# A change to a kernel

A Trainium2 kernel in Tile for eight cores. Each change is traced through the code before it is run; then its result is given, and at the end why.

## The inputs

From the reference program:

~~~python
D_MODEL = 1024
BATCH = 1
SEQ = 512
DEPTH = 2
CHUNK = 64
D_MIX = D_MODEL
D_CONV = D_MIX // 2
D_POOL = D_MIX - D_CONV
CONV_HEADS = 8
CONV_WIDTH = 31
POOL_WINDOWS = (2, 4, 8, 16)
N_POOL_GROUPS = len(POOL_WINDOWS)
POOL_GROUP = D_POOL // N_POOL_GROUPS
D_IN = 2 * D_CONV + D_POOL
PEER_HEADS = 8
N_KEYS = 128
N_EXPERTS = N_KEYS * N_KEYS
D_KEY = 256
D_HALF = D_KEY // 2
PEER_TOPK = 16
PEER_BLOCK = 128
EPS = 1e-6
kernel_name = "hybrid_conv_pool_peer_encoder"
_drawn_inputs = setup_float32
def setup_float32(seed: int = 0) -> dict:
    key = jax.random.key(0)
    ks = jax.random.split(key, 24)
    f32 = jnp.float32
    D = D_MODEL
    def nrm(k, shape, scale):
        return jax.random.normal(k, shape, f32) * scale
    return {
        "x": nrm(ks[0], (BATCH, SEQ, D), 1.0),
        "c": nrm(ks[1], (BATCH, D), 1.0),
        "w_ada": nrm(ks[2], (DEPTH, D, 6 * D), 0.5 * D ** -0.5),
        "b_ada": nrm(ks[3], (DEPTH, 6 * D), 0.02),
        "norm1_g": 1.0 + nrm(ks[4], (DEPTH, D), 0.05),
        "norm2_g": 1.0 + nrm(ks[5], (DEPTH, D), 0.05),
        "w_in": nrm(ks[6], (DEPTH, D, D_IN), D ** -0.5),
        "w_out": nrm(ks[7], (DEPTH, D_MIX, D), D_MIX ** -0.5),
        "conv_w": nrm(ks[8], (DEPTH, CONV_WIDTH, D_CONV), CONV_WIDTH ** -0.5),
        "conv_b": nrm(ks[9], (DEPTH, D_CONV), 0.02),
        "conv_ln_g": 1.0 + nrm(ks[10], (DEPTH, D_CONV), 0.05),
        "conv_ln_b": nrm(ks[11], (DEPTH, D_CONV), 0.02),
        "pool_w": nrm(ks[12], (DEPTH, N_POOL_GROUPS, POOL_GROUP, POOL_GROUP), POOL_GROUP ** -0.5),
        "pool_b": nrm(ks[13], (DEPTH, N_POOL_GROUPS, POOL_GROUP), 0.02),
        "pool_scale": 1.0 + nrm(ks[14], (DEPTH, D_POOL), 0.1),
        "peer_wq": nrm(ks[15], (DEPTH, D, PEER_HEADS * D_KEY), D ** -0.5),
        "peer_keys": nrm(ks[16], (DEPTH, PEER_HEADS, 2, N_KEYS, D_HALF), D_HALF ** -0.5),
        "peer_u": nrm(ks[17], (DEPTH, N_EXPERTS, D), D ** -0.5),
        "peer_v": nrm(ks[18], (DEPTH, N_EXPERTS, D), (PEER_HEADS * PEER_TOPK) ** -0.5),
        "final_g": 1.0 + nrm(ks[19], (D,), 0.05),
    }
def setup_float32(seed=0):
    import zlib
    import numpy as np
    out = dict(_drawn_inputs(seed))
    spreads = {}
    factors = {'norm1_g': 3.355,
     'norm2_g': 8.0,
     'conv_b': 8.0,
     'conv_ln_g': 5.498,
     'conv_ln_b': 8.0,
     'pool_b': 8.0,
     'peer_wq': 2.858,
     'peer_keys': 2.828,
     'peer_u': 3.158,
     'peer_v': 2.842}
    for name, (base, spread) in spreads.items():
        noise = np.random.default_rng([zlib.crc32(name.encode()), seed]).standard_normal(out[name].shape)
        drawn = base * np.exp(spread * noise) if base else spread * noise
        out[name] = __import__('jax').numpy.asarray(drawn.astype(out[name].dtype))
    for name, factor in factors.items():
        out[name] = (out[name] * factor).astype(out[name].dtype)
    return out
def setup_inputs():
    return {k: jnp.asarray(v).astype(jnp.bfloat16) for k, v in setup_float32(0).items()}
~~~

## The kernel

This version passes the check below. Lines that stand in the diff are not repeated here, as marked.

~~~python
import numpy as np
import concourse.bass as bass
from concourse import mybir
from concourse.kernels.custom_comms.mesh import tile_mesh_allgather_device, tile_mesh_alltoall_device
AF = mybir.ActivationFunctionType
ALU = mybir.AluOpType
AX = mybir.AxisListType
F32 = mybir.dt.float32
BF = mybir.dt.bfloat16
F16 = mybir.dt.float16
U32 = mybir.dt.uint32
I32 = mybir.dt.int32
GROUPS = [list(range(8))]
EPS = 1e-6
CORES = ("core_a", "core_b", "hbm")
def input_shard_spec():
    return {
        "x": (None, CORES, None),
        "w_ada": (None, None, CORES),
        "b_ada": (None, CORES),
        "conv_w": (None, None, CORES),
        "conv_b": (None, CORES),
        "pool_w": (None, ("core_a", "core_b"), None, "hbm"),
        "pool_b": (None, ("core_a", "core_b"), "hbm"),
        "pool_scale": (None, CORES),
        "peer_u": (None, CORES, None),
        "peer_v": (None, CORES, None),
    }
def _core_table():
    t = np.zeros((8, 128, 24), np.float32)
    for r in range(8):
        g = r // 2
        w = 2 << g
        t[r, :, 0:4] = [1.0, float(g >= 1), float(g >= 2), float(g >= 3)]
        t[r, :, 4] = 1.0 / w
        t[r, :, 8:24] = 1.0 / np.minimum(np.arange(16) + 1.0, float(w))
    return t.reshape(8 * 128, 24)
def kernel(tc, ins, outs):
    nc = tc.nc
    V, S, P, T = nc.vector, nc.scalar, nc.gpsimd, nc.tensor
    out = outs[0]
    with tc.sbuf_pool(name="sb", bufs=1) as sb, tc.psum_pool(name="ps", bufs=1) as ps:
        def st(shape, dt, name, tag=None, bufs=None):
            kw = {}
            if tag is not None:
                kw["tag"] = tag
            if bufs is not None:
                kw["bufs"] = bufs
            return sb.tile(shape, dt, name=name, **kw)
        def pt(shape, dt, name, tag, bufs):
            return ps.tile(shape, dt, name=name, tag=tag, bufs=bufs)
        def gather(o, i, pat="R p f -> S p R f"):
            tile_mesh_allgather_device(tc, o, i, pat, replica_groups=GROUPS)
        def a2a(o, i):
            tile_mesh_alltoall_device(tc, o, i, replica_groups=GROUPS)
# ... lines 56 to 78 stand in the diff
            for h in range(2):
                w = st([128, 4, 768], BF, f"wada{l}{h}", tag="u", bufs=3)
                pace(w[0:1, 0, 0:1], src)
# ... lines 82 to 87 stand in the diff
        P.iota(iotaf[:], pattern=[[1, 128]], base=0, channel_multiplier=-1, allow_small_or_imprecise_dtypes=True)
        idb = st([128, 128], BF, "idb")
        V.tensor_scalar(out=idb[:], in0=iotaf[:], scalar1=0.0, scalar2=None, op0=ALU.is_equal)
        idh = st([128, 128], F16, "idh")
        V.tensor_scalar(out=idh[:], in0=iotaf[:], scalar1=0.0, scalar2=None, op0=ALU.is_equal)
        id2 = st([128, 64], BF, "id2")
        V.tensor_tensor(out=id2[:], in0=idb[:, 0:64], in1=idb[:, 64:128], op=ALU.add)
        ones = st([128, 128], F32, "ones")
        V.memset(ones[:], 1.0 / 1024)
# ... lines 97 to 120 stand in the diff
        mods = {}
        def make_mod(l):
            mp = pt([128, 512], F32, f"mp{l}", "pM", 2)
            for cb in range(6):
                for k in range(8):
                    T.matmul(mp[:, 2 * cb:2 * cb + 2], lhsT=wada[l][k // 4][:, k % 4, 128 * cb:128 * cb + 128], rhs=condb[:, k, :], start=(k == 0), stop=(k == 7))
            mpc = st([128, 12], F32, f"mpc{l}")
            V.tensor_copy(out=mpc[:], in_=mp[:, 0:12])
# ... lines 129 to 143 stand in the diff
            w = {}
            w["wi"] = st([128, 8, 256], BF, f"wi{l}", tag="oh", bufs=3)
            src = ins["w_in"][l]
# ... lines 147 to 156 stand in the diff
            T.transpose(cps[:, 0:32], w["cw"][:], idb[0:32, 0:32])
            cwt = st([128, 32], BF, f"cwt{l}", tag="cwt", bufs=2)
            V.tensor_scalar(out=cwt[:], in0=cps[:, 0:32], scalar1=0.5, scalar2=None, op0=ALU.mult)
            dg = st([128, 31, 64], BF, f"dg{l}", tag="oh", bufs=3)
            P.tensor_tensor(out=dg[:], in0=id2[:].unsqueeze(1).broadcast_to([128, 31, 64]), in1=cwt[:, 0:31].unsqueeze(2).broadcast_to([128, 31, 64]), op=ALU.mult)
            w["dg"] = dg
            return w
        def load_wo(l, src=None):
            wo = st([128, 8, 1024], BF, f"wo{l}", tag="wo", bufs=1)
            pace(wo[0:1, 0, 0:1], src)
            pace(wo[64:65, 0, 0:1], src)
            nc.sync.dma_start(out=wo[0:64, :, :], in_=ins["w_out"][l, 0:512, :].rearrange("(r p) n -> p r n", p=64))
            nc.sync.dma_start(out=wo[64:128, :, :], in_=ins["w_out"][l, 512:1024, :].rearrange("(r p) n -> p r n", p=64))
            return wo
        def load_wq(l, src=None):
            ts = []
            for j in range(8):
                w = st([128, 2048], BF, f"wq{l}{j}", tag="wv", bufs=8)
                pace(w[0:1, 0:1], src)
                nc.sync.dma_start(out=w[:], in_=ins["peer_wq"][l, 128 * j:128 * j + 128, :])
                ts.append(w)
            return ts
        def load_v(l):
            ts = []
            for j in range(8):
                w = st([128, 2, 1024], BF, f"v{l}{j}", tag="wv", bufs=8)
                nc.sync.dma_start(out=w[:], in_=ins["peer_v"][l, 256 * j:256 * j + 256, :].rearrange("(q p) d -> p q d", p=128))
                ts.append(w)
            return ts
        uts = {0: [], 1: []}
        def load_u(l, j, src=None):
            w = st([128, 4, 1024], BF, f"u{l}{j}", tag="u", bufs=3)
# ... lines 189 to 204 stand in the diff
            nc.sync.dma_start(out=kn[:], in_=ins["peer_keys"][l].rearrange("h p k d -> k (h p) d"))
            kt = st([128, 16, 128], BF, f"kt{l}", tag="kt", bufs=1)
            for h in range(2):
                kp = pt([128, 1024], BF, f"kp{l}{h}", "pT", 1)
                for j in range(8):
                    T.transpose(kp[:, 128 * j:128 * j + 128], kn[:, 8 * h + j, :], idb[:])
                V.tensor_copy(out=kt[:, 8 * h:8 * h + 8, :].rearrange("p a b -> p (a b)"), in_=kp[:])
            return kt
        def rsqrt(v, name):
            n = v.shape[0]
            def f(nm, dt=F32):
                return st([n, 64], dt, f"{nm}{name}", tag=nm, bufs=1)
# ... lines 217 to 228 stand in the diff
            S.activation(sq[:], x[:], AF.Square)
            rp = pt([128, 512], F32, f"rp{name}", "pM", 2)
# ... lines 231 to 248 stand in the diff
            for nm, t in (("hi", hi), ("lo", lo)):
                g = st([128, 8, 512], F16, f"hg{nm}{l}", tag="r8", bufs=3)
# ... lines 251 to 262 stand in the diff
            V.scalar_tensor_tensor(out=u[:], in0=th[:], scalar=1.0, in1=zc[0:64, :], op0=ALU.add, op1=ALU.mult)
            V.tensor_copy(out=upad[0:64, 30:542], in_=u[:])
# ... lines 265 to 271 stand in the diff
            for t_ in (zp, sA, sB):
                P.memset(t_[:, 0:16], 0.0)
            S.activation(zp[:, 16:528], zq[:], AF.Copy)
            cur = zp
            for i, dst in enumerate((sA, sB, sA, sB)):
                sh = 1 << i
                V.scalar_tensor_tensor(out=dst[:, 16:528], in0=cur[:, 16 - sh:528 - sh], scalar=coret[:, i:i + 1], in1=cur[:, 16:528], op0=ALU.mult, op1=ALU.add)
                cur = dst
            pf = st([128, 512], F32, f"pf{l}", tag="m", bufs=6)
            V.scalar_tensor_tensor(out=pf[:], in0=cur[:, 16:528], scalar=coret[:, 4:5], in1=zp[:, 16:528], op0=ALU.mult, op1=ALU.subtract)
            V.tensor_tensor(out=pf[:, 0:16], in0=cur[:, 16:32], in1=coret[:, 8:24], op=ALU.mult)
            V.tensor_tensor(out=pf[:, 0:16], in0=pf[:, 0:16], in1=zp[:, 16:32], op=ALU.subtract)
            ph = st([128, 512], F16, f"ph{l}", tag="ph", bufs=2)
            V.tensor_copy(out=ph[:], in_=pf[:])
            pl = st([128, 512], F16, f"pl{l}", tag="ph", bufs=2)
            V.tensor_tensor(out=pl[:], in0=pf[:], in1=ph[:], op=ALU.subtract)
            pp = pt([128, 512], F32, f"pp{l}", "pV", 2)
            T.matmul(pp[64:128, :], lhsT=w["pw"][:], rhs=ph[:], start=True, stop=False)
            T.matmul(pp[64:128, :], lhsT=w["pw"][:], rhs=pl[:], start=False, stop=True)
            ys = st([128, 8, 64], F32, f"ys{l}", tag="ysm", bufs=1)
            S.activation(ys[0:64].rearrange("p a b -> p (a b)"), cv[:], AF.Identity, bias=vec[0:64, R_CB + l:R_CB + l + 1])
            ps2 = st([128, 2], F32, f"ps2{l}")
            V.tensor_scalar(out=ps2[64:128, 0:1], in0=vec[64:128, R_PS + l:R_PS + l + 1], scalar1=2.0, scalar2=None, op0=ALU.mult)
            V.tensor_scalar(out=ys[64:128].rearrange("p a b -> p (a b)"), in0=pp[64:128, :], scalar1=vec[64:128, R_PB + l:R_PB + l + 1], scalar2=ps2[64:128, 0:1], op0=ALU.add, op1=ALU.mult)
# ... lines 296 to 311 stand in the diff
            V.tensor_tensor(out=yc[:], in0=yc[:], in1=bc(vec[0:64, R_LB + 8 * l:R_LB + 8 * l + 8]), op=ALU.add)
            th2 = st([64, 8, 64], F32, f"th2{l}", tag="m", bufs=6)
            S.activation(th2[:], yc[:], AF.Tanh, scale=0.5)
            V.scalar_tensor_tensor(out=yr[0:64].rearrange("p a b -> p (a b)"), in0=th2[:].rearrange("p a b -> p (a b)"), scalar=1.0, in1=yc[:].rearrange("p a b -> p (a b)"), op0=ALU.add, op1=ALU.mult)
            yh = st([128, 8, 64], F16, f"yh{l}", tag="hi", bufs=1)
            V.tensor_copy(out=yh[:], in_=yr[:])
            yl = st([128, 8, 64], F16, f"yl{l}", tag="lo", bufs=1)
            V.tensor_tensor(out=yl[:], in0=yr[:], in1=yh[:], op=ALU.subtract)
            mx = pt([128, 512], F32, f"mx{l}", "pA", 2)
# ... lines 321 to 332 stand in the diff
            gather(hg[:], hi[:])
            on_h2(hg[0:1, 0, 0:1])
            qs = []
            for g in range(2):
                qp = pt([128, 512], F32, f"qp{l}{g}", "pM", 2)
                for j in range(8):
                    c0 = 128 * (8 * g + j)
                    for i, t in enumerate((hi, lo)):
                        for b in range(8):
                            T.matmul(qp[:, 64 * j:64 * j + 64], lhsT=wq[b][:, c0:c0 + 128], rhs=t[:, 64 * b:64 * b + 64], start=(i == 0 and b == 0), stop=(i == 1 and b == 7))
                qh = st([128, 8, 64], F16, f"qh{l}{g}", tag="qh", bufs=2)
                S.activation(qh[:].rearrange("p a b -> p (a b)"), qp[:], AF.Copy)
                ql = st([128, 8, 64], F16, f"ql{l}{g}", tag="ql", bufs=2)
                V.tensor_tensor(out=ql[:].rearrange("p a b -> p (a b)"), in0=qp[:], in1=qh[:].rearrange("p a b -> p (a b)"), op=ALU.subtract)
# ... lines 347 to 353 stand in the diff
                    for p in range(2):
# ... lines 355 to 360 stand in the diff
                    s2 = st([128, 128], F32, f"s2{l}{c}{r}", tag="s2", bufs=2)
                    V.max(out=tv[:, r, 0:8], in_=sp[:, r, :])
                    V.max_index(out=ti[:, r, 0:8], in_max=tv[:, r, 0:8], in_values=sp[:, r, :])
                    V.match_replace(out=s2[:], in_to_replace=tv[:, r, 0:8], in_values=sp[:, r, :], imm_value=-3.0e38)
                    V.max(out=tv[:, r, 8:16], in_=s2[:])
                    V.max_index(out=ti[:, r, 8:16], in_max=tv[:, r, 8:16], in_values=s2[:])
                tif = st([128, 4, 16], F16, f"tif{l}{c}", tag="tif", bufs=2)
                V.tensor_copy(out=tif[:], in_=ti[:])
                comb = st([128, 2, 16, 16], F32, f"cb{l}{c}", tag="cb", bufs=1)
                tvv = tv[:].rearrange("q (h p) k -> q h p k", p=2)
                for h2 in range(2):
                    V.tensor_tensor(out=comb[:, h2], in0=tv[:, 2 * h2, :].unsqueeze(2).broadcast_to([128, 16, 16]), in1=tv[:, 2 * h2 + 1, :].unsqueeze(1).broadcast_to([128, 16, 16]), op=ALU.add)
                bv = st([128, 2, 16], F32, f"bv{l}{c}", tag="bv", bufs=2)
                bj = st([128, 2, 16], U32, f"bj{l}{c}", tag="bj", bufs=2)
                for h2 in range(2):
                    cf = comb[:, h2].rearrange("q a b -> q (a b)")
                    c2 = st([128, 256], F32, f"c2{l}{c}{h2}", tag="c2", bufs=2)
                    V.max(out=bv[:, h2, 0:8], in_=cf)
                    V.max_index(out=bj[:, h2, 0:8], in_max=bv[:, h2, 0:8], in_values=cf)
                    V.match_replace(out=c2[:], in_to_replace=bv[:, h2, 0:8], in_values=cf, imm_value=-3.0e38)
                    V.max(out=bv[:, h2, 8:16], in_=c2[:])
                    V.max_index(out=bj[:, h2, 8:16], in_max=bv[:, h2, 8:16], in_values=c2[:])
# ... lines 383 to 391 stand in the diff
                abf = st([128, 2, 2, 16], F16, f"abf{l}{c}", tag="abf", bufs=2)
                V.tensor_copy(out=abf[:], in_=ab[:])
                pk = st([128, 3, 2, 16], F32, f"pk{l}{c}", tag="pk", bufs=2)
                for p in range(2):
                    e1 = st([128, 2, 16, 16], F16, f"e1{l}{c}{p}", tag="e1", bufs=2)
                    for h2 in range(2):
# ... lines 398 to 408 stand in the diff
                    def pb(j):
                        return pqh[:, j, 16 * h:16 * h + 16].unsqueeze(1).broadcast_to([128, 128, 16])
                    oh1 = st([128, 128, 16], F16, f"oh1{l}{c}{h}", tag="oh", bufs=3)
                    V.tensor_tensor(out=oh1[:], in0=iotae[:], in1=pb(0), op=ALU.is_equal)
                    V.tensor_tensor(out=oh1[:], in0=oh1[:], in1=pb(2), op=ALU.mult)
                    oh2 = st([128, 128, 16], F16, f"oh2{l}{c}{h}", tag="oh", bufs=3)
                    V.tensor_tensor(out=oh2[:], in0=iotae[:], in1=pb(1), op=ALU.is_equal)
                    for q in range(4):
# ... lines 417 to 423 stand in the diff
                a2a(g[:].rearrange("p r i t -> p r (i t)"), gs[:])
                return g
            aw = st([128, 16, 2, 8, 32], F16, f"aw{l}", tag="wo", bufs=1)
            def a_tile(e):
                ap = pt([128, 512], F32, f"ap{l}{e}", "pA", 2)
# ... lines 429 to 494 stand in the diff
        ob = st([128, 8, 64], BF, "ob", tag="hi", bufs=1)
        V.tensor_tensor(out=ob[:], in0=t[:], in1=bc(vec[:, R_FG:R_FG + 8]), op=ALU.mult)
        op = pt([128, 1024], BF, "op", "pT", 1)
        for b in range(8):
            h = b // 4
            T.transpose(op[64 * h:64 * h + 64, 128 * (b % 4):128 * (b % 4) + 128], ob[:, b, :], idb[:])
        os_ = st([128, 512], BF, "os_", tag="lo", bufs=1)
        V.tensor_copy(out=os_[:], in_=op[:, 0:512])
        og = st([128, 8, 512], BF, "og", tag="r8", bufs=3)
        gather(og[:], os_[:])
        for h in range(2):
            nc.sync.dma_start(out=out[0, :, 512 * h:512 * h + 512].rearrange("(r t) n -> t r n", t=64), in_=og[64 * h:64 * h + 64])
~~~

## The check

Each version is built for the chip and then run in the instruction-level simulator with its race detector on. The run must end, and the outputs must be finite and agree with the reference within bounds. A version can fail by a data race, a semaphore race, a deadlock, NaN or inf, wrong values, a read of memory that it has not written, or a refusal by the build. The simulator fills memory that was never written with NaN and refuses most reads of bytes that still belong to an earlier tile. Tile gives a tile its slot at its first write; tiles of one tag take their slots in the order in which the code first writes them, while other ready work may be reordered; a deadlock over slots is found when the kernel is built.

## Change 1, to the kernel above

~~~diff
--- before.py
+++ after.py
@@ -56,23 +56,22 @@
         def pace(tile_, src):
             if src is not None:
                 P.tensor_copy(out=tile_, in_=src)
+        def after(a, b):
+            info = mybir.DependencyInfo(mybir.DependencyClass.NoSync, mybir.DependencyReason.DATA)
+            tc.add_manual_dep(a.ins, b.ins.name, info, reason="order")
         table = nc.inline_tensor(_core_table())
         pid = nc.sync.partition_id()
+        rowa = st([64, 128], BF, "rowa")
         rows = st([128, 128], BF, "rows")
+        R_C, R_B, R_N1 = 0, 8, 32
+        R_N2, R_FG, R_LG, R_LB, R_CB, R_PB, R_PS = 0, 16, 32, 48, 64, 66, 68
+        V.memset(rowa[:], 0.0)
         V.memset(rows[:], 0.0)
-        R_N1, R_N2, R_FG, R_B, R_C, R_LG, R_LB, R_CB, R_PB, R_PS = 0, 16, 32, 40, 52, 60, 76, 92, 94, 96
         xin = st([64, 1024], BF, "xin", tag="m", bufs=6)
-        nc.sync.dma_start(out=rows[R_C:R_C + 8, :], in_=ins["c"].rearrange("o (b p) -> (o b) p", p=128))
-        nc.sync.dma_start(out=rows[R_B:R_B + 12, :], in_=ins["b_ada"].rearrange("l (b p) -> (l b) p", p=128))
-        nc.scalar.dma_start(out=rows[R_N1:R_N1 + 16, :], in_=ins["norm1_g"].rearrange("l (b p) -> (l b) p", p=128))
-        nc.scalar.dma_start(out=rows[R_N2:R_N2 + 16, :], in_=ins["norm2_g"].rearrange("l (b p) -> (l b) p", p=128))
-        nc.scalar.dma_start(out=rows[R_FG:R_FG + 8, :], in_=ins["final_g"].rearrange("(b p) -> b p", p=128))
-        nc.scalar.dma_start(out=rows[R_LG:R_LG + 16, 0:64], in_=ins["conv_ln_g"].rearrange("l (b p) -> (l b) p", p=64))
-        nc.scalar.dma_start(out=rows[R_LB:R_LB + 16, 0:64], in_=ins["conv_ln_b"].rearrange("l (b p) -> (l b) p", p=64))
-        nc.scalar.dma_start(out=rows[R_CB:R_CB + 2, 0:64], in_=ins["conv_b"][:, :])
-        nc.scalar.dma_start(out=rows[R_PB:R_PB + 2, 64:128], in_=ins["pool_b"].rearrange("l g p -> l (g p)"))
-        nc.scalar.dma_start(out=rows[R_PS:R_PS + 2, 64:128], in_=ins["pool_scale"][:, :])
-        nc.sync.dma_start(out=xin[:], in_=ins["x"][0])
+        nc.sync.dma_start(out=rowa[R_C:R_C + 8, :], in_=ins["c"].rearrange("o (b p) -> (o b) p", p=128))
+        nc.scalar.dma_start(out=xin[:], in_=ins["x"][0])
+        nc.sync.dma_start(out=rowa[R_B:R_B + 12, :], in_=ins["b_ada"].rearrange("l (b p) -> (l b) p", p=128))
+        nc.scalar.dma_start(out=rowa[R_N1:R_N1 + 16, :], in_=ins["norm1_g"].rearrange("l (b p) -> (l b) p", p=128))
         wada = {}
         def load_wada(l, src=None):
             wada[l] = []
@@ -82,6 +81,19 @@
                 nc.sync.dma_start(out=w[:], in_=ins["w_ada"][l, 512 * h:512 * h + 512, :].rearrange("(k p) n -> p k n", p=128))
                 wada[l].append(w)
         load_wada(0)
+        cws = {}
+        for l in range(2):
+            cws[l] = st([32, 128], BF, f"cw{l}")
+            V.memset(cws[l][:], 0.0)
+            nc.scalar.dma_start(out=cws[l][0:31, 0:64], in_=ins["conv_w"][l])
+            nc.scalar.dma_start(out=cws[l][0:31, 64:128], in_=ins["conv_w"][l])
+        nc.scalar.dma_start(out=rows[R_N2:R_N2 + 16, :], in_=ins["norm2_g"].rearrange("l (b p) -> (l b) p", p=128))
+        nc.scalar.dma_start(out=rows[R_FG:R_FG + 8, :], in_=ins["final_g"].rearrange("(b p) -> b p", p=128))
+        nc.scalar.dma_start(out=rows[R_LG:R_LG + 16, 0:64], in_=ins["conv_ln_g"].rearrange("l (b p) -> (l b) p", p=64))
+        nc.scalar.dma_start(out=rows[R_LB:R_LB + 16, 0:64], in_=ins["conv_ln_b"].rearrange("l (b p) -> (l b) p", p=64))
+        nc.scalar.dma_start(out=rows[R_CB:R_CB + 2, 0:64], in_=ins["conv_b"][:, :])
+        nc.scalar.dma_start(out=rows[R_PB:R_PB + 2, 64:128], in_=ins["pool_b"].rearrange("l g p -> l (g p)"))
+        nc.scalar.dma_start(out=rows[R_PS:R_PS + 2, 64:128], in_=ins["pool_scale"][:, :])
         coret = st([128, 24], F32, "coret")
         nc.sync.dma_start(out=coret[:], in_=table[bass.ds(pid * 128, 128), :])
         iotaf = st([128, 128], F32, "iotaf", tag="m", bufs=6)
@@ -97,24 +109,28 @@
         ones5 = st([64, 64], F32, "ones5")
         V.memset(ones5[:], 1.0 / 512)
         iotae = st([128, 128, 16], F16, "iotae")
-        P.iota(iotae[:], pattern=[[1, 128], [0, 16]], base=0, channel_multiplier=0, allow_small_or_imprecise_dtypes=True)
         iotak = st([128, 16, 16], F16, "iotak")
         P.iota(iotak[:], pattern=[[1, 16], [0, 16]], base=0, channel_multiplier=0, allow_small_or_imprecise_dtypes=True)
         upad = st([128, 542], F16, "upad")
         V.memset(upad[:, 0:30], 0.0)
-        vps = pt([128, 1024], BF, "vps", "pT", 1)
-        T.transpose(vps[:, 0:128], rows[:], idb[:])
-        vec = st([128, 128], F32, "vec")
-        V.tensor_copy(out=vec[:], in_=vps[:, 0:128])
         xps = pt([128, 1024], BF, "xps", "pT", 1)
         for b in range(8):
             T.transpose(xps[:, 64 * b:64 * b + 64], xin[:, 128 * b:128 * b + 128], idb[0:64, 0:64])
         xT = st([128, 8, 64], F32, "xT0", tag="x", bufs=3)
         V.tensor_copy(out=xT[:].rearrange("p a b -> p (a b)"), in_=xps[:, 0:512])
+        vps = pt([128, 512], BF, "vps", "pG", 1)
+        T.transpose(vps[:, 0:64], rowa[:], idb[0:64, 0:64])
+        veca = st([128, 64], F32, "veca")
+        V.tensor_copy(out=veca[:], in_=vps[:, 0:64])
+        vec = st([128, 128], F32, "vec")
+        def late_vecs():
+            vp2 = pt([128, 512], BF, "vp2", "pG", 1)
+            T.transpose(vp2[:, 0:128], rows[:], idb[:])
+            V.tensor_copy(out=vec[:], in_=vp2[:, 0:128])
         cth = st([128, 8], F32, "cth")
-        S.activation(cth[:], vec[:, R_C:R_C + 8], AF.Tanh, scale=0.5)
+        S.activation(cth[:], veca[:, R_C:R_C + 8], AF.Tanh, scale=0.5)
         cond = st([128, 8], F32, "cond")
-        V.scalar_tensor_tensor(out=cond[:], in0=cth[:], scalar=1.0, in1=vec[:, R_C:R_C + 8], op0=ALU.add, op1=ALU.mult)
+        V.scalar_tensor_tensor(out=cond[:], in0=cth[:], scalar=1.0, in1=veca[:, R_C:R_C + 8], op0=ALU.add, op1=ALU.mult)
         condb = st([128, 8, 2], F16, "condb")
         V.tensor_copy(out=condb[:, :, 0], in_=cond[:])
         V.tensor_tensor(out=condb[:, :, 1], in0=cond[:], in1=condb[:, :, 0], op=ALU.subtract)
@@ -129,15 +145,20 @@
             m6 = st([128, 6], F32, f"m6{l}")
             mv = mpc[:].rearrange("p (a b) -> p a b", b=2)
             V.tensor_tensor(out=m6[:], in0=mv[:, :, 0], in1=mv[:, :, 1], op=ALU.add)
-            V.scalar_tensor_tensor(out=m6[:], in0=m6[:], scalar=0.5, in1=vec[:, R_B + 6 * l:R_B + 6 * l + 6], op0=ALU.mult, op1=ALU.add)
+            V.scalar_tensor_tensor(out=m6[:], in0=m6[:], scalar=0.5, in1=veca[:, R_B + 6 * l:R_B + 6 * l + 6], op0=ALU.mult, op1=ALU.add)
             mg = st([128, 8, 6], F32, f"mg{l}")
             gather(mg[:], m6[:])
-            m = st([128, 48], F32, f"mod{l}")
-            V.tensor_copy(out=m[:], in_=mg[:].rearrange("p a b -> p (a b)"))
-            V.scalar_tensor_tensor(out=m[:, 8:16], in0=m[:, 8:16], scalar=1.0, in1=vec[:, R_N1 + 8 * l:R_N1 + 8 * l + 8], op0=ALU.add, op1=ALU.mult)
-            V.scalar_tensor_tensor(out=m[:, 32:40], in0=m[:, 32:40], scalar=1.0, in1=vec[:, R_N2 + 8 * l:R_N2 + 8 * l + 8], op0=ALU.add, op1=ALU.mult)
-            V.tensor_scalar(out=m[:, 16:24], in0=m[:, 16:24], scalar1=0.5, scalar2=None, op0=ALU.mult)
-            mods[l] = m
+            mods[l] = m = st([128, 48], F32, f"mod{l}")
+            src = mg[:].rearrange("p a b -> p (a b)")
+            V.scalar_tensor_tensor(out=m[:, 8:16], in0=src[:, 8:16], scalar=1.0, in1=veca[:, R_N1 + 8 * l:R_N1 + 8 * l + 8], op0=ALU.add, op1=ALU.mult)
+            V.tensor_copy(out=m[:, 0:8], in_=src[:, 0:8])
+            return src
+        def finish_mod(l, src):
+            m = mods[l]
+            V.tensor_copy(out=m[:, 24:32], in_=src[:, 24:32])
+            V.tensor_copy(out=m[:, 40:48], in_=src[:, 40:48])
+            V.scalar_tensor_tensor(out=m[:, 32:40], in0=src[:, 32:40], scalar=1.0, in1=vec[:, R_N2 + 8 * l:R_N2 + 8 * l + 8], op0=ALU.add, op1=ALU.mult)
+            V.tensor_scalar(out=m[:, 16:24], in0=src[:, 16:24], scalar1=0.5, scalar2=None, op0=ALU.mult)
         def bc(ap):
             return ap.unsqueeze(2).broadcast_to([ap.shape[0], ap.shape[1], 64])
         def load_mix(l):
@@ -147,10 +168,7 @@
             nc.sync.dma_start(out=w["wi"][:, :, 0:64], in_=src[:, bass.ds(pid * 64, 64)].rearrange("(k p) n -> p k n", p=128))
             nc.sync.dma_start(out=w["wi"][:, :, 64:128], in_=src[:, bass.ds(pid * 64 + 512, 64)].rearrange("(k p) n -> p k n", p=128))
             nc.sync.dma_start(out=w["wi"][:, :, 128:256], in_=src[:, bass.ds((pid // 2) * 128 + 1024, 128)].rearrange("(k p) n -> p k n", p=128))
-            w["cw"] = st([32, 128], BF, f"cw{l}", tag="cw", bufs=2)
-            P.memset(w["cw"][:], 0.0)
-            nc.sync.dma_start(out=w["cw"][0:31, 0:64], in_=ins["conv_w"][l])
-            nc.sync.dma_start(out=w["cw"][0:31, 64:128], in_=ins["conv_w"][l])
+            w["cw"] = cws[l]
             w["pw"] = st([128, 64], BF, f"pw{l}", tag="pw", bufs=2)
             nc.sync.dma_start(out=w["pw"][:], in_=ins["pool_w"][l, 0])
             cps = pt([128, 1024], BF, f"cps{l}", "pT", 1)
@@ -189,16 +207,19 @@
             pace(w[0:1, 0, 0:1], src)
             nc.sync.dma_start(out=w[:], in_=ins["peer_u"][l, 512 * j:512 * j + 512, :].rearrange("(q p) d -> p q d", p=128))
             return w
-        def flip_u(l, w):
+        def flip_u(l, w, behind=None, dve=True):
             for q in range(4):
                 e = len(uts[l])
-                tp = pt([128, 1024], BF, f"tp{l}{e}", "pT", 1)
+                tp = pt([128, 1024], BF, f"tp{l}{e}", "pT", 1) if q % 2 == 0 else pt([128, 1024], BF, f"tp{l}{e}", "pG", 1)
                 for b in range(8):
-                    T.transpose(tp[:, 128 * b:128 * b + 128], w[:, q, 128 * b:128 * b + 128], idb[:])
+                    i = T.transpose(tp[:, 128 * b:128 * b + 128], w[:, q, 128 * b:128 * b + 128], idb[:])
+                    if behind is not None:
+                        after(i, behind)
                 uT = st([128, 8, 128], BF, f"uT{l}{e}", tag="uT", bufs=16)
-                eng = S.copy if e % 2 == 0 else V.tensor_copy
+                eng = V.tensor_copy if dve and e % 2 == 1 else S.copy
                 eng(out=uT[:].rearrange("p a b -> p (a b)"), in_=tp[:])
                 uts[l].append(uT)
+            return i
         def load_keys(l, src=None):
             kn = st([128, 16, 128], BF, f"kn{l}", tag="s8", bufs=1)
             pace(kn[0:1, 0, 0:1], src)
@@ -217,12 +238,12 @@
             ve, ih, y, vh, t1 = f("rs_v"), f("rs_i", I32), f("rs_y"), f("rs_h"), f("rs_t")
             V.tensor_scalar(out=ve[:], in0=v, scalar1=EPS, scalar2=None, op0=ALU.add)
             V.tensor_scalar(out=ih[:], in0=ve[:].bitcast(I32), scalar1=1, scalar2=None, op0=ALU.logical_shift_right)
-            V.tensor_scalar(out=y[:].bitcast(I32), in0=ih[:], scalar1=-1.0, scalar2=float(0x5F3759DF), op0=ALU.mult, op1=ALU.add)
+            V.tensor_scalar(out=y[:].bitcast(I32), in0=ih[:], scalar1=-1.0, scalar2=float(0x5F376908), op0=ALU.mult, op1=ALU.add)
             V.tensor_scalar(out=vh[:], in0=ve[:], scalar1=-0.5, scalar2=None, op0=ALU.mult)
-            for _ in range(3):
+            for k in (1.50087896, 1.50000057):
                 V.tensor_tensor(out=t1[:], in0=y[:], in1=y[:], op=ALU.mult)
                 V.tensor_tensor(out=t1[:], in0=t1[:], in1=vh[:], op=ALU.mult)
-                V.scalar_tensor_tensor(out=y[:], in0=t1[:], scalar=1.5, in1=y[:], op0=ALU.add, op1=ALU.mult)
+                V.scalar_tensor_tensor(out=y[:], in0=t1[:], scalar=k, in1=y[:], op0=ALU.add, op1=ALU.mult)
             return y
         def rms_rstd(x, name):
             sq = st([128, 8, 64], F32, f"sq{name}", tag="m", bufs=6)
@@ -231,18 +252,21 @@
             for b in range(8):
                 T.matmul(rp[:, 0:64], lhsT=ones[:], rhs=sq[:, b, :], start=(b == 0), stop=(b == 7))
             return rsqrt(rp[:, 0:64], name)
+        last = {}
         def norm_mod(x, a, b, name):
+            xa = st([128, 8, 64], F32, f"xa{name}", tag="m", bufs=6)
+            V.tensor_tensor(out=xa[:], in0=x[:], in1=bc(a), op=ALU.mult)
             rs = rms_rstd(x, name)
             t = st([128, 8, 64], F32, f"t{name}", tag="m", bufs=6)
-            V.tensor_tensor(out=t[:], in0=x[:], in1=rs[:].unsqueeze(1).broadcast_to([128, 8, 64]), op=ALU.mult)
-            V.tensor_tensor(out=t[:], in0=t[:], in1=bc(a), op=ALU.mult)
+            V.tensor_tensor(out=t[:], in0=xa[:], in1=rs[:].unsqueeze(1).broadcast_to([128, 8, 64]), op=ALU.mult)
+            hi = st([128, 512], F16, f"hi{name}", tag="hi", bufs=1)
+            hv = hi[:].rearrange("p (a b) -> p a b", b=64)
+            V.tensor_tensor(out=hv, in0=t[:], in1=bc(b), op=ALU.add)
             V.tensor_tensor(out=t[:], in0=t[:], in1=bc(b), op=ALU.add)
-            hi = st([128, 512], F16, f"hi{name}", tag="hi", bufs=1)
-            V.tensor_copy(out=hi[:], in_=t[:].rearrange("p a b -> p (a b)"))
             lo = st([128, 512], F16, f"lo{name}", tag="lo", bufs=1)
-            V.tensor_tensor(out=lo[:], in0=t[:].rearrange("p a b -> p (a b)"), in1=hi[:], op=ALU.subtract)
+            last[name] = V.tensor_tensor(out=lo[:], in0=t[:].rearrange("p a b -> p (a b)"), in1=hi[:], op=ALU.subtract)
             return hi, lo
-        def mixer(l, x, w, on_lo, on_yr):
+        def mixer(l, x, w, on_lo, on_wait, on_yr, on_conv, on_var):
             m = mods[l]
             hi, lo = norm_mod(x, m[:, 8:16], m[:, 0:8], f"a{l}")
             hg = []
@@ -251,12 +275,15 @@
                 gather(g[:], t[:])
                 hg.append(g)
             wo = on_lo(hg[1][0:1, 0, 0:1])
+            held = on_wait(last[f"a{l}"])
             zc = pt([128, 512], F32, f"zc{l}", "pA", 2)
             zq = pt([128, 512], F32, f"zq{l}", "pA", 2)
-            for z, c0 in ((zc, 0), (zq, 128)):
-                for i, g in enumerate(hg):
+            for i, g in enumerate(hg):
+                for z, c0 in ((zc, 0), (zq, 128)):
                     for b in range(8):
-                        T.matmul(z[:], lhsT=w["wi"][:, b, c0:c0 + 128], rhs=g[:, :, 64 * b:64 * b + 64], start=(i == 0 and b == 0), stop=(i == 1 and b == 7))
+                        j = T.matmul(z[:], lhsT=w["wi"][:, b, c0:c0 + 128], rhs=g[:, :, 64 * b:64 * b + 64], start=(i == 0 and b == 0), stop=(i == 1 and b == 7))
+                        if held is not None:
+                            after(j, held)
             th = st([64, 512], F32, f"th{l}", tag="m", bufs=6)
             S.activation(th[:], zc[64:128, :], AF.Tanh, scale=0.5)
             u = st([64, 512], F32, f"uu{l}", tag="m", bufs=6)
@@ -265,7 +292,7 @@
             V.tensor_tensor(out=upad[64:128, 30:542], in0=u[:], in1=upad[0:64, 30:542], op=ALU.subtract)
             cv = pt([64, 512], F32, f"cv{l}", "pV", 2)
             for k in range(31):
-                T.matmul(cv[:], lhsT=w["dg"][:, k, :], rhs=upad[:, k:k + 512], start=(k == 0), stop=(k == 30))
+                cvi = T.matmul(cv[:], lhsT=w["dg"][:, k, :], rhs=upad[:, k:k + 512], start=(k == 0), stop=(k == 30))
             zp = st([128, 528], F32, f"zp{l}", tag="m", bufs=6)
             sA = st([128, 528], F32, f"sA{l}", tag="m", bufs=6)
             sB = st([128, 528], F32, f"sB{l}", tag="m", bufs=6)
@@ -296,16 +323,20 @@
             yr = st([128, 8, 64], F32, f"yr{l}", tag="yrm", bufs=1)
             a2a(yr[:], ys[:])
             on_yr(yr[0:1, 0, 0:1])
+            held = on_conv(cvi)
             mu = pt([128, 512], F32, f"mu{l}", "pM", 2)
             for b in range(8):
-                T.matmul(mu[0:64, 0:64], lhsT=ones5[:], rhs=yr[0:64, b, :], start=(b == 0), stop=(b == 7))
+                mi = T.matmul(mu[0:64, 0:64], lhsT=ones5[:], rhs=yr[0:64, b, :], start=(b == 0), stop=(b == 7))
+            if held is not None:
+                after(mi, held)
             yc = st([64, 8, 64], F32, f"yc{l}", tag="m", bufs=6)
             V.tensor_tensor(out=yc[:], in0=yr[0:64], in1=mu[0:64, 0:64].unsqueeze(1).broadcast_to([64, 8, 64]), op=ALU.subtract)
             sq = st([64, 8, 64], F32, f"ysq{l}", tag="m", bufs=6)
             S.activation(sq[:], yc[:], AF.Square)
             va = pt([128, 512], F32, f"va{l}", "pM", 2)
             for b in range(8):
-                T.matmul(va[0:64, 0:64], lhsT=ones5[:], rhs=sq[:, b, :], start=(b == 0), stop=(b == 7))
+                vi = T.matmul(va[0:64, 0:64], lhsT=ones5[:], rhs=sq[:, b, :], start=(b == 0), stop=(b == 7))
+            held = on_var(vi)
             rs = rsqrt(va[0:64, 0:64], f"l{l}")
             V.tensor_tensor(out=yc[:], in0=yc[:], in1=bc(vec[0:64, R_LG + 8 * l:R_LG + 8 * l + 8]), op=ALU.mult)
             V.tensor_tensor(out=yc[:], in0=yc[:], in1=rs[:].unsqueeze(1).broadcast_to([64, 8, 64]), op=ALU.mult)
@@ -321,12 +352,14 @@
             for b in range(8):
                 for i, t in enumerate((yh, yl)):
                     for r in range(8):
-                        T.matmul(mx[:, 64 * b:64 * b + 64], lhsT=wo[:, r, 128 * b:128 * b + 128], rhs=t[:, r, :], start=(i == 0 and r == 0), stop=(i == 1 and r == 7))
+                        j = T.matmul(mx[:, 64 * b:64 * b + 64], lhsT=wo[:, r, 128 * b:128 * b + 128], rhs=t[:, r, :], start=(i == 0 and r == 0), stop=(i == 1 and r == 7))
+                        if held is not None:
+                            after(j, held)
             xn = st([128, 8, 64], F32, f"x1{l}", tag="x", bufs=3)
             V.tensor_tensor(out=xn[:], in0=mx[:].rearrange("p (a b) -> p a b", b=64), in1=bc(m[:, 16:24]), op=ALU.mult)
             V.tensor_tensor(out=xn[:], in0=xn[:], in1=x[:], op=ALU.add)
             return xn
-        def peer(l, x, wq, kt, on_h2, on_g0, on_g1):
+        def peer(l, x, wq, kt, on_h2, on_g0, on_g1, on_v):
             m = mods[l]
             hi, lo = norm_mod(x, m[:, 32:40], m[:, 24:32], f"b{l}")
             hg = st([128, 8, 512], F16, f"h2g{l}", tag="r8", bufs=3)
@@ -347,7 +380,8 @@
                 qs.append((qh, ql))
             vt = load_v(l)
             gr = []
-            def scores(c):
+            sps = []
+            for c in range(2):
                 sp = pt([128, 4, 128], F32, f"sp{l}{c}", "pM", 2)
                 for h in range(8):
                     hq, h2 = h % 4, h // 4
@@ -355,6 +389,9 @@
                         hp = 2 * h + p
                         for i in range(2):
                             T.matmul(sp[32 * hq:32 * hq + 32, 2 * h2 + p, :], lhsT=qs[hp // 8][i][:, hp % 8, 32 * c:32 * c + 32], rhs=kt[:, hp, :], start=(i == 0), stop=(i == 1), tile_position=(0, 32 * hq))
+                sps.append(sp)
+            def select(c):
+                sp = sps[c]
                 tv = st([128, 4, 16], F32, f"tv{l}{c}", tag="tv", bufs=2)
                 ti = st([128, 4, 16], U32, f"ti{l}{c}", tag="ti", bufs=2)
                 for r in range(4):
@@ -383,9 +420,6 @@
                 sm = st([128, 2, 16], F32, f"sm{l}{c}", tag="sm", bufs=2)
                 V.tensor_tensor(out=sm[:], in0=bv[:], in1=bv[:, :, 0:1].broadcast_to([128, 2, 16]), op=ALU.subtract)
                 S.activation(sm[:], sm[:], AF.Exp)
-                ss = st([128, 2], F32, f"ss{l}{c}", tag="ss", bufs=2)
-                V.tensor_reduce(out=ss[:], in_=sm[:], axis=AX.X, op=ALU.add)
-                V.reciprocal(out=ss[:], in_=ss[:])
                 ab = st([128, 2, 2, 16], U32, f"ab{l}{c}", tag="ab", bufs=2)
                 V.tensor_scalar(out=ab[:, 0], in0=bj[:], scalar1=4, scalar2=None, op0=ALU.logical_shift_right)
                 V.tensor_scalar(out=ab[:, 1], in0=bj[:], scalar1=15, scalar2=None, op0=ALU.bitwise_and)
@@ -398,11 +432,16 @@
                         V.tensor_tensor(out=e1[:, h2], in0=abf[:, p, h2].unsqueeze(1).broadcast_to([128, 16, 16]), in1=iotak[:], op=ALU.is_equal)
                         V.tensor_tensor(out=e1[:, h2], in0=e1[:, h2], in1=tif[:, 2 * h2 + p, :].unsqueeze(2).broadcast_to([128, 16, 16]), op=ALU.mult)
                         V.tensor_reduce(out=pk[:, p, h2, :], in_=e1[:, h2].rearrange("q a k -> q k a"), axis=AX.X, op=ALU.add)
+                ss = st([128, 2], F32, f"ss{l}{c}", tag="ss", bufs=2)
+                V.tensor_reduce(out=ss[:], in_=sm[:], axis=AX.X, op=ALU.add)
+                V.reciprocal(out=ss[:], in_=ss[:])
                 V.tensor_tensor(out=pk[:, 2], in0=sm[:], in1=ss[:].unsqueeze(2).broadcast_to([128, 2, 16]), op=ALU.mult)
                 pq = st([128, 3, 32], F32, f"pq{l}{c}", tag="pq", bufs=2)
                 V.transpose(pq[:].rearrange("q a b -> q (a b)"), pk[:].rearrange("q a b c -> q (a b c)"))
                 pqh = st([128, 3, 32], F16, f"pqh{l}{c}", tag="pqh", bufs=2)
                 V.tensor_copy(out=pqh[:], in_=pq[:])
+                return pqh
+            def build(c, pqh):
                 gs = st([128, 8, 512], F16, f"gs{l}{c}", tag="s8", bufs=1)
                 gv = gs[:].rearrange("p r (i t) -> p (r i) t", t=32)
                 for h in range(2):
@@ -417,7 +456,7 @@
                         gp = pt([128, 4, 128], F32, f"gp{l}{c}{h}{q}", "pG", 1)
                         for t in range(4):
                             T.matmul(gp[:, t, :], lhsT=oh2[:, :, 4 * q + t], rhs=oh1[:, :, 4 * q + t], start=True, stop=True)
-                        eng = V.tensor_copy if q % 2 == 0 else S.copy
+                        eng = S.copy
                         t0 = 16 * h + 4 * q
                         eng(out=gv[:, :, t0:t0 + 4].rearrange("p i t -> p t i"), in_=gp[:])
                 g = st([128, 8, 16, 32], F16, f"gr{l}{c}", tag="r8", bufs=3)
@@ -429,66 +468,79 @@
                 for b in range(8):
                     T.matmul(ap[:], lhsT=uts[l][e][:, b, :], rhs=hg[:, :, 64 * b:64 * b + 64], start=(b == 0), stop=(b == 7))
                 S.activation(aw[:, e].rearrange("p c r t -> p r c t"), ap[:].rearrange("p (r c t) -> p r c t", r=8, c=2), AF.Gelu)
-            gr = [scores(c) for c in range(2)]
-            for e in range(16):
-                a_tile(e)
-            on_g0(gr[0][0:1, 0, 0, 0:1])
-            on_g1(gr[1][0:1, 0, 0, 0:1])
             xn = st([128, 8, 64], F32, f"x2{l}", tag="x", bufs=3)
-            for c in range(2):
+            def weigh(c, g):
                 for e in range(16):
-                    V.tensor_tensor(out=aw[:, e, c], in0=aw[:, e, c], in1=gr[c][:, :, e, :], op=ALU.mult)
+                    V.tensor_tensor(out=aw[:, e, c], in0=aw[:, e, c], in1=g[:, :, e, :], op=ALU.mult)
+            def values(c):
                 ysd = st([128, 8, 256], F16, f"ysd{l}{c}", tag="s8", bufs=1)
                 for b in range(8):
                     yp = pt([128, 512], F32, f"yp{l}{c}{b}", "pV", 2)
                     for e in range(16):
-                        T.matmul(yp[:, 0:256], lhsT=vt[e // 2][:, e % 2, 128 * b:128 * b + 128], rhs=aw[:, e, c], start=(e == 0), stop=(e == 15))
+                        last["v"] = T.matmul(yp[:, 0:256], lhsT=vt[e // 2][:, e % 2, 128 * b:128 * b + 128], rhs=aw[:, e, c], start=(e == 0), stop=(e == 15))
                     eng = V.tensor_copy if b % 2 == 0 else S.copy
                     eng(out=ysd[:, :, 32 * b:32 * b + 32], in_=yp[:, 0:256].rearrange("p (r t) -> p r t", t=32))
                 yrv = st([128, 8, 256], F16, f"yrv{l}{c}", tag="r8", bufs=3)
                 a2a(yrv[:], ysd[:])
+                return yrv
+            def finish(c, yrv):
                 yt = pt([128, 512], F32, f"yt{l}{c}", "pM", 2)
                 for r in range(8):
                     T.matmul(yt[:, 0:256], lhsT=idh[:], rhs=yrv[:, r, :], start=(r == 0), stop=(r == 7))
                 xc = xn[:, :, 32 * c:32 * c + 32]
                 V.tensor_tensor(out=xc, in0=yt[:, 0:256].rearrange("p (a b) -> p a b", b=32), in1=m[:, 40:48].unsqueeze(2).broadcast_to([128, 8, 32]), op=ALU.mult)
                 V.tensor_tensor(out=xc, in0=xc, in1=x[:, :, 32 * c:32 * c + 32], op=ALU.add)
+            g0 = build(0, select(0))
+            for e in range(16):
+                a_tile(e)
+            p1 = select(1)
+            on_g0(g0[0:1, 0, 0, 0:1])
+            weigh(0, g0)
+            g1 = build(1, p1)
+            on_g1(g1[0:1, 0, 0, 0:1])
+            y0 = values(0)
+            weigh(1, g1)
+            y1 = values(1)
+            finish(0, y0)
+            on_v(last["v"])
+            finish(1, y1)
             return xn
-        make_mod(0)
         mixw = load_mix(0)
-        kt = load_keys(0)
-        ld = {}
-        flip_u(0, load_u(0, 0))
+        mg0 = make_mod(0)
+        P.iota(iotae[:], pattern=[[1, 128], [0, 16]], base=0, channel_multiplier=0, allow_small_or_imprecise_dtypes=True)
+        ld = {"u0": load_u(0, 0, mg0[0:1, 0:1])}
+        def none(*a):
+            return None
         def on_lo0(src):
-            ld["wo"] = load_wo(0, src)
-            flip_u(0, load_u(0, 1, src))
-            return ld["wo"]
+            late_vecs()
+            finish_mod(0, mg0)
+            ld["u1"] = load_u(0, 1, src)
+            ld["u2"] = load_u(0, 2, src)
+            return load_wo(0, src)
         def on_yr0(src):
             ld["wq"] = load_wq(0, src)
-        x1 = mixer(0, xT, mixw, on_lo0, on_yr0)
+            ld["u3"] = load_u(0, 3, src)
+            ld["kt"] = load_keys(0, src)
+        x1 = mixer(0, xT, mixw, on_lo0, lambda i: flip_u(0, ld["u0"], i), on_yr0, lambda i: flip_u(0, ld["u1"], i), lambda i: flip_u(0, ld["u2"], i))
         def on_h20(src):
-            flip_u(0, load_u(0, 2, src))
-            flip_u(0, load_u(0, 3, src))
+            pass
         def on_g00(src):
             load_wada(1, src)
             ld["mix"] = load_mix(1)
-            ld["kt"] = load_keys(1, src)
-            make_mod(1)
+            ld["mg"] = make_mod(1)
+            finish_mod(1, ld["mg"])
         def on_g10(src):
             ld["u"] = [load_u(1, j, src) for j in range(3)]
-        x2 = peer(0, x1, ld["wq"], kt, on_h20, on_g00, on_g10)
-        for j in range(3):
-            flip_u(1, ld["u"][j])
+        uq = uts[0]
+        x2 = peer(0, x1, ld["wq"], ld["kt"], lambda src: flip_u(0, ld["u3"], last["b0"]), on_g00, on_g10, lambda i: flip_u(1, ld["u"][0], i))
         def on_lo1(src):
-            ld["wo"] = load_wo(1, src)
-            flip_u(1, load_u(1, 3, src))
-            return ld["wo"]
+            ld["u3"] = load_u(1, 3, src)
+            return load_wo(1, src)
         def on_yr1(src):
             ld["wq"] = load_wq(1, src)
-        x3 = mixer(1, x2, ld["mix"], on_lo1, on_yr1)
-        def none(src):
-            pass
-        x4 = peer(1, x3, ld["wq"], ld["kt"], none, none, none)
+            ld["kt"] = load_keys(1, src)
+        x3 = mixer(1, x2, ld["mix"], on_lo1, lambda i: flip_u(1, ld["u"][1], i), on_yr1, lambda i: flip_u(1, ld["u"][2], i), lambda i: flip_u(1, ld["u3"], i))
+        x4 = peer(1, x3, ld["wq"], ld["kt"], none, none, none, none)
         rs = rms_rstd(x4, "f")
         t = st([128, 8, 64], F32, "tf", tag="m", bufs=6)
         V.tensor_tensor(out=t[:], in0=x4[:], in1=rs[:].unsqueeze(1).broadcast_to([128, 8, 64]), op=ALU.mult)
~~~

### Trace

1. The hunks, in order.
- 56: adds `after`; splits the small vectors into `rowa` [64,128] and `rows`, with new row offsets; `xin` moves to the scalar queue.
- 82: `cws[l]` untagged, loaded early; the `rows` DMAs move down.
- 97: `iotae` iota removed here; `vps` moves to PSUM tag "pG"; new `veca`; `vec` is written in `late_vecs` through `vp2` ("pG").
- 129: `make_mod` split, `finish_mod` added.
- 147: `w["cw"] = cws[l]`.
- 189: `flip_u` alternates "pT" and "pG", gains `behind`, returns the last transpose.
- 217: `rsqrt` has a new constant and two iterations.
- 231: `norm_mod` adds `xa` (tag "m"), writes `hi` directly, records `last[name]`.
- 251, 265, 296, 321: callbacks in `mixer`, `zc`/`zq` loops swapped, `after` edges on matmuls.
- 347 to 417: both `sp` formed first, `select`/`build` split, `ss` moved, `gp` copies on ScalarE only.
- 429: `weigh`, `values`, `finish`; new driver order, with moved loads on tags "u", "s8", "wo", "uT".

2. Row offsets. In `rowa`: c at 0:8, b_ada at 8:20, norm1_g at 32:48, all inside 64 rows and memset first. In `rows`: 0:16, 16:24, 32:48, 48:64, 64:66, 66:68, 68:70, with no overlap. `T.transpose(vps[:, 0:64], rowa[:], idb[0:64, 0:64])` has an even count, and `veca` serves R_C, R_B and R_N1 everywhere they are printed.

3. Is `vec` read before it is written? `on_lo0` calls `late_vecs()` and then `finish_mod(0, mg0)`, the first reader. The mixer's reads of R_CB, R_PS and R_LG come after `wo = on_lo(...)`. `m[:, 0:16]` comes from `make_mod`, and the other columns come from `finish_mod` before `bc(m[:, 16:24])`. `iotae` is written after `make_mod(0)`, well before `build`.

4. PSUM banks. pM 2, pA 2, pV 2, pT 1, pG 1 make 8. A [128,1024] BF tile is 2048 bytes, and so is `gp` [128,4,128] F32, so "pG" stays one bank. `zc` and `zq` are two live tiles in two banks, so the interleaved groups do not clear each other's bits. Both `sp` take the two "pM" slots after `qp` 0 and 1 are released by `qh`/`ql`. In `on_g00`, `mp1` takes the slot of `sp` 0, released by `select(0)`.

5. What does `after(a, b)` record? It calls `add_manual_dep(a.ins, b.ins.name, ...)`. The name, and `after(i, behind)`, read as "a behind b". The builder's code is not printed, so both readings are traced. Under "a behind b" every edge points at an instruction traced earlier: flips behind `last["a0"]`, `zc` matmuls behind the last flip, `mi` behind flip u1, `mx` behind flip u2. Such edges follow program order and close no cycle. Under the opposite reading, `last["a0"]` would wait for flip u0, which waits for the `zc` matmuls, which need `hg` from `lo`, which is a cycle. No finding rests on which reading holds.

6. Tag "u", 3 slots, in write order: wada00, wada01, u00, u01, u02, u03, wada10, wada11, u10, u11, u12, u13. u00 takes slot three. u01 and u02 need the wada tiles, released by `make_mod(0)`. u03 needs u00, flipped at `on_wait`. wada10 and wada11 need u01 and u02, both flipped in mixer 0. u10 needs u03, flipped at `on_h2`. u11 and u12 need `make_mod(1)`, traced in `on_g00` before `on_g10`. u13 needs u10, flipped at `on_v`. Each release is traced before the write that needs it.

7. Tag "uT", 16 slots. `uts[0]` gains 4 each at `on_wait`, `on_conv`, `on_var` and `on_h2`, so 16 exist before `a_tile(0..15)`. Layer 1's first flip is at `on_v`, after all `a_tile` reads; the other three come in mixer 1. The order j = 0..3 is kept, so e still matches the expert block.

8. Tag "r8", 3 slots, in peer: hg, g0, g1, yrv0, yrv1. yrv0 needs hg (released after `a_tile`, traced earlier). yrv1 needs g0 (`weigh(0, g0)`, earlier). The next mixer's two gathers need g1 and yrv0, read by `weigh(1)` and `finish(0)`. Tag "s8", 1 slot: kn0, gs0, gs1, ysd0, ysd1, kn1; every tile is consumed before its successor is written. `kt1` is now written in `on_yr1`, after layer 0's score matmuls.

9. Tag "oh", 3 slots: wi0, dg0, four of `build(0)`, wi1, dg1 (from `on_g00`), four of `build(1)`. Earlier wi1 and dg1 came after all eight. Now they are traced before `build(1, p1)` and are read only in mixer 1, which needs x2, which needs g1. That leaves one slot during `build(1)`. `oh1` for h=0 takes it. `oh2` then needs a slot while `oh1` is still held for `T.matmul(gp[:, t, :], lhsT=oh2[...], rhs=oh1[...])`, and that matmul needs `oh2`.

10. Can the order be escaped? wi1 is first written by `nc.sync.dma_start(out=w["wi"][:, :, 0:64], ...)` and dg1 by `P.tensor_tensor(out=dg[:], ...)`. Tiles of one tag are first written in code order, so both take slots before `oh1{0}{1}{0}`. By hand: wi0, dg0 and oh1(c0,h0) fill slots A, B, C. wi0 and dg0 are released in mixer 0. oh2(c0,h0) takes A, oh1(c0,h1) takes B, and oh2(c0,h1) takes C after the h0 matmuls. wi1 and dg1 take two slots, and oh1(c1,h0) takes the third. oh2(c1,h0) waits for a release. wi1 waits on `zc` of layer 1, dg1 on `cv` of layer 1, and oh1 on the `gp` matmul. All three depend on oh2 being written. The call order `on_g0(...)`, `weigh(0, g0)`, `g1 = build(1, p1)` is printed, as are `load_mix(1)` inside `on_g00` and `bufs=3` at all four sites, so the cycle holds on every schedule.

11. Remaining places. Tag "wo": wo0, aw0, wo1, aw1, unchanged in order. Tag "m" gains `xa`, live together with `sq` and `t`, within 6 slots. `hi` is still fp16 of t+b and `lo` the remainder; `t` is updated after `hv` reads it. In `rsqrt`, two iterations from the tuned constant with 1.50087896 and 1.50000057 leave an error near 1e-6, far below bf16 output precision. `ss` still precedes its use in `pk[:, 2]`. `pqh` has 2 slots for c = 0 and 1. SBUF grows by `rowa`, `veca` and little else.

12. Weighing. The slot cycle on tag "oh" in layer 0's `build(1)` is certain and is found when the kernel is built, before any value is computed. The opposite reading of `after` would also give a cycle. No printed line points to an earlier refusal for space or operands. The forecast is a deadlock.

Verdict before the run: it deadlocks (chance of passing: 4 in 100).

### Result

The version deadlocked.

~~~text
concourse.bass_interp.DeadlockException: Deadlock detected!
Tile oh2010_1709 (needed by I-1710, InstTensorTensor from kernel.py::454) is waiting for a slot of tag 'oh' of pool 'sb' (bufs=3); all of that tag's slots are held by dg1_1619, oh1010_1706, wi1_1609.
Tile yp002_1817 (needed by I-1818, InstMatmult from kernel.py::480) is waiting for a slot of tag 'pV' of pool 'ps' (bufs=2); all of that tag's slots are held by yp000_1781, yp001_1799.
If the tiles on a line above must be live at the same time, raise bufs= for their tag or give some of them another tag.
Core 0, ins I-1712, InstMatmult from kernel.py::458 deadlocked waiting for instruction I-1710, InstTensorTensor from kernel.py::454 to complete in instruction I-1712
Core 0, ins I-1713, InstMatmult from kernel.py::458 deadlocked waiting for instruction I-1710, InstTensorTensor from kernel.py::454 to complete in instruction I-1713
Core 0, ins I-1713, InstMatmult from kernel.py::458 deadlocked waiting for instruction I-1712, InstMatmult from kernel.py::458 to start in instruction I-1713
Core 0, ins I-1714, InstMatmult from kernel.py::458 deadlocked waiting for instruction I-1713, InstMatmult from kernel.py::458 to start in instruction I-1714
Core 0, ins I-1715, InstMatmult from kernel.py::458 deadlocked waiting for instruction I-1713, I
~~~

## Trying a fix

Steps 9 and 10 found this fault: `oh2010_1709` is their oh2(c1,h0), and the holders `wi1_1609`, `dg1_1619` and `oh1010_1706` are their three. The `yp002_1817` line follows from it: `ysd00` waits for `gs01` on tag "s8". Layer 1's mix tiles must follow `build(1, p1)`.

~~~diff
--- before.py
+++ after.py
@@ -527,8 +527,8 @@
         def on_g00(src):
             load_wada(1, src)
-            ld["mix"] = load_mix(1)
             ld["mg"] = make_mod(1)
             finish_mod(1, ld["mg"])
         def on_g10(src):
+            ld["mix"] = load_mix(1)
             ld["u"] = [load_u(1, j, src) for j in range(3)]
         uq = uts[0]
~~~

All eight one-hot tiles of layer 0 are now written before `wi1` and `dg1`, and each pair is released by its own `gp` matmuls. No tile grows. `make_mod(1)` reads nothing from `load_mix(1)`, and `cps1` finds "pT" free after the flips of u03. The slots named in the message show that mixer 0 with its `after` edges was scheduled. The remaining risk is a later fault in layer 1 or in the values, neither of which has run yet. Chance of passing: 82 in 100.

The patched version passed the check.

The pass confirms the cycle on tag "oh" and shows that no second fault stood behind it in this check; the patched version was not run on a chip. The patch cures the fault. It gives up tracing layer 1's mix loads ahead of `build(1, p1)`; the rest of the change stays. The try's sentence that the mix tiles must follow `build(1, p1)` was too strict: the message also names a larger `bufs=` or another tag, and neither was tried. `load_mix(0)` needs no such move, since `zc`, `zq` and `cv` of mixer 0 read its tiles without needing any one-hot tile.

## Why change 1 failed

The rule stated with the check decides the case: a tile gets its slot at its first write, and tiles of one tag are first written in code order. Before the change, `gr = [scores(c) for c in range(2)]` stood ahead of `on_g0(...)`, so all of layer 0's one-hot tiles came before layer 1's mix tiles, and three slots were enough.

On a chip. The build stops while the instructions are being ordered, so no program exists and nothing reaches a chip.

On a chip. The build stops while the instructions are being ordered, so no program exists and nothing reaches a chip.

The trace in hindsight. Steps 9 and 10 decided it, and they hold. Step 5 left the direction of `after` open because the builder's code is not printed; the patched version keeps every `after` edge and passes, so those edges close no cycle. Step 11's `rsqrt` error "near 1e-6" was an estimate that no run tested alone; the pass shows only that the outputs stay within bounds. Step 4 counted the "pV" banks but did not follow their slots.

To carry over. When a change moves a prefetch earlier into a tag shared with working tiles, list that tag's tiles in write order and subtract the slots the prefetched tiles hold until their late readers. Where those readers depend on the working tiles, what remains must cover the working tiles that have to be live at once, here two for the `gp` matmul.
